# A change to a kernel

A Trainium2 kernel in Tile. Each change is traced through the code before it is run; then its result is given, and at the end why.

## The inputs

From the reference program:

~~~python
D_MODEL = 1024
BATCH = 1
SEQ = 512
DEPTH = 2
DEC_BATCH = 8
DEC_SEQ = 8
PAST_LEN = 2048
PAGE_SIZE = 128
N_A_LAYERS = DEPTH // 2
N_B_LAYERS = DEPTH - N_A_LAYERS
EXPAND = 2
D_INNER = EXPAND * D_MODEL
A_HEAD_K = 128
A_HEADS = D_INNER // A_HEAD_K
A_HEAD_V = D_INNER // A_HEADS
A_CHUNK = 32
B_HEAD_DIM = 64
B_HEADS = D_INNER // B_HEAD_DIM
B_KV_HEADS = B_HEADS // 8
B_GROUP = B_HEADS // B_KV_HEADS
WINDOW = 128
KV_WIDTH = 2 * B_KV_HEADS * B_HEAD_DIM
EPS = 1e-6
F32 = jnp.float32
kernel_name = 'yoco_hgrn2_swa_sink_step'
_drawn_inputs = setup_inputs
def setup_inputs(seed: int = 0) -> dict:
    key = jax.random.key(seed)
    ks = jax.random.split(key, 17)
    nrm = lambda k, shape, s=1.0: s * jax.random.normal(k, shape, F32)
    wb = min(WINDOW, PAST_LEN)
    return {
        'x_prompt': nrm(ks[0], (BATCH, SEQ, D_MODEL)),
        'x_sample': nrm(ks[1], (DEC_BATCH, DEC_SEQ, D_MODEL)),
        'state_hgrn': nrm(ks[2], (N_A_LAYERS, DEC_BATCH, A_HEADS, A_HEAD_K, A_HEAD_V), 0.3),
        'cache_kv_window': nrm(ks[3], (DEC_BATCH, wb, 2, B_KV_HEADS, B_HEAD_DIM)),
        'w_in_a': nrm(ks[4], (N_A_LAYERS, D_MODEL, 4 * D_INNER), D_MODEL ** -0.5),
        'w_out_a': nrm(ks[5], (N_A_LAYERS, D_INNER, D_MODEL), D_INNER ** -0.5),
        'norm_a': 1.0 + nrm(ks[6], (N_A_LAYERS, D_MODEL), 0.02),
        'onorm_a': 1.0 + nrm(ks[7], (N_A_LAYERS, A_HEAD_V), 0.02),
        'lower_bounds_a': 1.0 + nrm(ks[8], (N_A_LAYERS, D_INNER), 0.5),
        'norm_kv': 1.0 + nrm(ks[9], (D_MODEL,), 0.02),
        'w_kv': nrm(ks[10], (D_MODEL, KV_WIDTH), D_MODEL ** -0.5),
        'w_in_b': nrm(ks[11], (N_B_LAYERS, D_MODEL, 2 * D_INNER), D_MODEL ** -0.5),
        'w_out_b': nrm(ks[12], (N_B_LAYERS, D_INNER, D_MODEL), D_INNER ** -0.5),
        'norm_b': 1.0 + nrm(ks[13], (N_B_LAYERS, D_MODEL), 0.02),
        'sinks_b': nrm(ks[14], (N_B_LAYERS, B_HEADS)),
        'norm_f': 1.0 + nrm(ks[15], (D_MODEL,), 0.02),
    }
def setup_inputs(seed=0):
    import zlib
    import numpy as np
    out = dict(_drawn_inputs(seed))
    spreads = {}
    factors = {'state_hgrn': 2.936,
     'onorm_a': 5.14,
     'norm_kv': 2.845,
     'norm_b': 8.0,
     'sinks_b': 7.788,
     'norm_f': 2.846}
    for name, (base, spread) in spreads.items():
        noise = np.random.default_rng([zlib.crc32(name.encode()), seed]).standard_normal(out[name].shape)
        drawn = base * np.exp(spread * noise) if base else spread * noise
        out[name] = jnp.asarray(drawn.astype(out[name].dtype))
    for name, factor in factors.items():
        out[name] = (out[name] * factor).astype(out[name].dtype)
    return out
~~~

## The kernel

This version passes the check below. Parts that the changes do not touch are left out, as marked.

~~~python
import math
from contextlib import ExitStack
import concourse.bass as bass
import concourse.tile as tile
from concourse import mybir
from concourse._compat import with_exitstack
from concourse.masks import make_identity
F32 = mybir.dt.float32
F32R = mybir.dt.float32r
I32 = mybir.dt.int32
U8 = mybir.dt.uint8
AF = mybir.ActivationFunctionType
ALU = mybir.AluOpType
PSUM = bass.MemoryType.PSUM
P = 128
D = 1024
KT = D // P
LP = 512
DB = 8
DL = 8
LS = DB * DL
T = LP + LS
HN = T // 2
DI = 2048
NH = 16
NC = LP // P
NHB = 32
HD = 64
NG = 4
EPS = 1e-6
# ... lines 31 to 36 stand in the diff
    return bass.AP(
        tensor=a.tensor,
        offset=a.offset + p0 * pd[0] + off,
        ap=[[pd[0], pd[1] if np_ is None else np_]] + [list(d) for d in dims],
    )
@with_exitstack
def yoco_kernel(
    ctx: ExitStack,
# ... lines 45 to 66 left out
    kvw_sample,
):
    nc = tc.nc
    act, dve, pool, pe, sp = nc.scalar, nc.vector, nc.gpsimd, nc.tensor, nc.sync
    act.preload_act_table_set("natural_log_exp_and_others")
# ... lines 72 to 83 stand in the diff
    dve.memset(ones, 1.0)
    eps_c = cst.tile([P, 1], F32, name="eps_c")
    dve.memset(eps_c, EPS)
    vecs = cst.tile([64, P], F32, name="vecs")
    dve.memset(vecs, 0.0)
    row = 0
    vcol = {}
    for name, ap, n in (
        ("norm_a", norm_a.rearrange("o (k p) -> (o k) p", p=P), KT),
        ("norm_kv", norm_kv.rearrange("(k p) -> k p", p=P), KT),
        ("norm_b", norm_b.rearrange("o (k p) -> (o k) p", p=P), KT),
        ("norm_f", norm_f.rearrange("(k p) -> k p", p=P), KT),
# ... lines 96 to 105 left out
    def vec(name, i):
        r, _ = vcol[name]
# ... lines 108 to 119 left out
    lndf = cst.tile([P, NH], F32, name="lndf")
# ... lines 121 to 138 left out
    with tc.tile_pool(name="mtp", bufs=1) as mtp:
# ... lines 140 to 155 left out
    bmask = cst.tile([P, DB], F32, name="bmask")
    bi = cst.tile([P, DB], I32, name="bi")
    pool.iota(bi, [[0, DB]], base=0, channel_multiplier=1)
    dve.tensor_scalar(bi, bi, 63, None, ALU.bitwise_and)
    dve.tensor_scalar(bi, bi, 3, None, ALU.logical_shift_right)
    dve.tensor_tensor(bmask, bi, ti[:, :DB], ALU.is_equal)
# ... lines 162 to 176 stand in the diff
        for n, (k, w, x) in enumerate(terms):
            for j in js:
                pe.matmul(
                    pm[:, j, :HN],
                    w[:, k * width + c0 : k * width + c0 + P],
                    x(k, j),
                    start=n == 0,
                    stop=n == len(terms) - 1,
                )
    def xview(t):
        return lambda k, j: t[:, k, j * HN : (j + 1) * HN]
    def ps2(pm):
        return pm[:, :, :HN]
    def s2(t):
        return t.rearrange("p (j n) -> p j n", j=2)
    with tc.tile_pool(name="start", bufs=1) as stp:
# ... lines 193 to 198 left out
        for i in range(5):
            n = P if i < 4 else LS
            xt = stp.tile([P, D], F32, name=f"xt{i}")
            src = x_prompt[0, i * P : (i + 1) * P, :] if i < 4 else x_sample.rearrange("b t d -> (b t) d")
# ... lines 203 to 208 left out
        act.activation(rst, ssq, AF.Ln, bias=eps_c, scale=1.0 / D)
        act.activation(rst, rst, AF.Exp, scale=-0.5)
        for k in range(KT):
            pt = misc(f"pt0_{k}")
# ... lines 213 to 215 left out
        pt = misc("pt0_s")
# ... lines 217 to 219 left out
        pb = main("pb0")
        diag = stp.tile([P, 5, P], F32, name="diag")
        for i in range(5):
            n = P if i < 4 else LS
            dve.tensor_scalar(diag[:n, i, :n], ident[:n, :n], rst[:n, i : i + 1], None, ALU.mult)
            pe.matmul(
                pb[:, i // 4, (i % 4) * P : (i % 4) * P + n], ones[:n, :], diag[:n, i, :n], start=True, stop=True
            )
        dve.tensor_copy(rbc[:, :LP], pb[:, 0, :])
        dve.tensor_copy(rbc[:, LP:], pb[:, 1, :LS])
        for k in range(KT):
            u = tmp0[k % 2]
# ... lines 232 to 282 stand in the diff
        r = slice(j * HN, (j + 1) * HN)
        for k in range(0, KT, 2):
            sq = pool_.tile([P, 2, HN], F32, tag="nsq", name=f"nsq_{name}{j}_{k}", bufs=2)
            act.activation(sq, hT[:, k : k + 2, r], AF.Square)
            for c in range(2):
                pe.matmul(pss[:, :HN], ones, sq[:, c, :], start=k + c == 0, stop=k + c == KT - 1)
        rt = pool_.tile([P, HN], F32, tag="nr", name=f"nr_{name}{j}", bufs=2)
        act.activation(rt, pss[:, :HN], AF.Ln, bias=eps_c, scale=1.0 / D)
        act.activation(rt, rt, AF.Exp, scale=-0.5)
        return rt
    def scaled(rt, gname, hi, lo, pool_, j):
        r = slice(j * HN, (j + 1) * HN)
# ... lines 295 to 299 left out
    with ExitStack() as actx:
        wk = actx.enter_context(tc.tile_pool(name="wk", bufs=1))
        ogp = actx.enter_context(tc.tile_pool(name="ogp", bufs=5))
        per = actx.enter_context(tc.tile_pool(name="per", bufs=1))
# ... lines 304 to 311 left out
        for i in range(2):
# ... lines 313 to 324 left out
            OFF.append(per.tile([P, 2, NC, 4], F32, name=f"OFF{i}"))
        def tt(name, tag="t", bufs=5):
            return wk.tile([P, T], F32, tag=tag, name=name, bufs=bufs)
        def log1pexp(ps, name):
            l = tt(f"l{name}")
            act.activation(s2(l), ps2(ps), AF.Abs)
            act.activation(l, l, AF.Exp, scale=-1.0)
            act.activation(l, l, AF.Ln, bias=1.0)
            return l
        def silu_arg(ps, name):
            l = log1pexp(ps, name)
            dve.scalar_tensor_tensor(s2(l), ps2(ps), 0.0, s2(l), ALU.min, ALU.subtract)
            act.activation(l, l, AF.Exp)
            return l
        def weights_in(h, part):
            c = part * DI + h * P
            return split_weights(w_in_a[0, :, c : c + P].rearrange("(k p) c -> p k c", p=P), f"a{h}_{part}")
        def head_main(h):
            st = {}
            KQ = wk.tile([P, 2, T], F32, tag="KQ", name=f"KQ{h}", bufs=2)
            NB = wk.tile([P, 2, T], F32, tag="NB", name=f"NB{h}", bufs=2)
            st["KQ"], st["NB"] = KQ, NB
# ... lines 347 to 358 stand in the diff
            lf = tt(f"lf{h}", tag="lf", bufs=1)
            dve.tensor_add(lf, l, ka)
            X = Xs[h % 2]
            X4 = X.rearrange("p (n j) -> p n j", j=4)
            L4 = lf.rearrange("p (n j) -> p n j", j=4)
            dve.tensor_scalar(X4[:, :, 2:4], L4[:, :, 2:4], -CLAMP, None, ALU.max)
            dve.tensor_add(X4[:, :, 3:4], X4[:, :, 3:4], X4[:, :, 2:3])
            dve.tensor_scalar(X4[:, :, 0:1], L4[:, :, 1:2], -1.0, CLAMP, ALU.mult, ALU.min)
            dve.tensor_tensor_scan(NB[:, 1, :], rmask, lf, 0.0, ALU.mult, ALU.add)
# ... lines 368 to 381 stand in the diff
            vt = wk.tile([P, NC, P], F32, tag="vt", name=f"vt{h}", bufs=2)
            act.copy(vt.rearrange("p c e -> p (c e)"), pvt)
            pvs = misc(f"pvs{h}")
            pe.transpose(pvs[:, 0:P], iT[:, LP:], ident)
            vsh = wk.tile([P, P], F32R, tag="vsh", name=f"vsh{h}", bufs=1)
            vsl = wk.tile([P, P], F32R, tag="vsl", name=f"vsl{h}", bufs=1)
            vs = wk.tile([LS, P], F32, tag="vs", name=f"vs{h}", bufs=2)
            act.copy(vsh, pvs[:, 0:P])
            act.copy(vs, pvs[:LS, 0:P])
            dve.tensor_tensor(vsl, pvs[:, 0:P], vsh.bitcast(F32), ALU.subtract)
            vbs = []
            for half in range(2):
                vb = []
                for nm, vv in (("h", vsh), ("l", vsl)):
                    t = wk.tile([P, 4, P], F32R, tag=f"vb{nm}{half}", name=f"vb{nm}{half}_{h}", bufs=1)
                    pool.tensor_tensor(
                        t,
                        view(vv.bitcast(F32), [[0, 4], [1, P]]),
                        view(bmask, [[1, 4], [0, P]], off=4 * half),
                        ALU.mult,
                    )
                    vb.append(t)
                vbs.append(vb)
            st["v"] = vt, vs, vbs
            w = weights_in(h, 3)
# ... lines 407 to 414 stand in the diff
            return view(t.rearrange("p a n -> p (a n)"), [[2 * h, nblk], [T + h, 2], [1, h]])
        def lref(t, h, nblk):
            return view(t.rearrange("p a n -> p (a n)"), [[2 * h, nblk], [T, 2], [0, h]], off=h - 1)
        def flat(t, h, nblk):
            return t[:, : 2 * h * nblk].rearrange("p (n s j) -> p n s j", s=2, j=h)
        def head_rec(h, st):
            KQ, NB, sg = st["KQ"], st["NB"], st["sg"]
            vt, vs, vbs = st["v"]
# ... lines 423 to 484 left out
            KL = wk.tile([P, 2, T], F32, tag="KL", name=f"KL{h}", bufs=1)
# ... lines 486 to 491 left out
            for c in range(NC):
                c0 = c * P
# ... lines 494 to 512 left out
            for hh, mu in ((8, m8u), (4, m4u), (0, mlu)):
                pl = misc(f"pl{hh}_{h}")
                for c in range(NC):
                    c0 = c * P
                    if hh:
                        lt, rt = Gs[hh][:, c0 : c0 + P], Gs[hh][:, c0 : c0 + P]
                    else:
                        lt, rt = KL[:, 0, c0 : c0 + P], KL[:, 1, c0 : c0 + P]
# ... lines 521 to 546 left out
            ks = wk.tile([P, P], F32R, tag="ks", name=f"ks{h}", bufs=1)
# ... lines 548 to 568 left out
            po = misc(f"poT{h}")
# ... lines 570 to 624 left out
            act.activation(sq, sq, AF.Exp, scale=-0.5)
            dve.scalar_tensor_tensor(osb, osb, vec("onorm", 0), sq, ALU.mult, ALU.mult)
            dve.tensor_mul(osb, osb, sg)
            oh = ogp.tile([P, T], F32R, tag="oh", name=f"oh{h}")
            ol = ogp.tile([P, T], F32R, tag="ol", name=f"ol{h}")
            act.copy(oh, osb)
            dve.tensor_tensor(ol, osb, oh.bitcast(F32), ALU.subtract)
            return oh, ol
        outs = []
        st = head_main(0)
        for h in range(NH):
            outs.append(head_rec(h, st))
# ... lines 637 to 646 stand in the diff
        dve.tensor_tensor(amask[:, 0, :], ti, si, ALU.is_lt)
        dve.tensor_tensor(amask[:, 1, :], ti, si, ALU.is_gt)
        dve.tensor_scalar(amask, amask, NEG, None, ALU.mult)
        smask = per.tile([P, 4, 192], F32, name="smask")
        tmpb = tc.tile_pool(name="tmpb", bufs=1)
# ... lines 652 to 655 left out
        for bp in range(1, 4):
            dve.tensor_copy(smask[:, bp, :P], smask[:, 0, :P])
# ... lines 658 to 665 left out
        for bp in range(4):
# ... lines 667 to 673 left out
        snk = per.tile([P, NHB], F32, name="snk")
        sp.dma_start(snk, bass.AP(tensor=sinks_b.tensor, offset=sinks_b.offset, ap=[[0, P], [1, NHB]]))
        nsnk = per.tile([P, NHB], F32, name="nsnk")
        dve.tensor_scalar(nsnk, snk, -1.0, None, ALU.mult)
        snr = per.tile([P, NG], F32, name="snr")
        nsnr = per.tile([P, NG], F32, name="nsnr")
# ... lines 680 to 683 left out
        dve.tensor_tensor(smk8, ph8, ti[:, :8], ALU.is_equal)
        s8 = per.tile([P, NG, 8], F32, name="s8")
        dve.tensor_tensor(s8, snk.rearrange("p (g h) -> p g h", h=8), view(smk8, [[0, NG], [1, 8]]), ALU.mult)
        dve.tensor_reduce(snr, s8, mybir.AxisListType.X, ALU.add)
# ... lines 688 to 694 stand in the diff
            kcT = per.tile([P, DB, P], F32, tag="kcT", name=f"kcT{c}", bufs=1)
            for b2 in range(2):
                pt = misc(f"pkc{c}_{b2}")
                for q in range(4):
                    pe.transpose(pt[:, q * P : (q + 1) * P], ck[:, b2 * 4 + q, :], ident)
                act.copy(kcT[:, 4 * b2 : 4 * b2 + 4, :], pt.rearrange("p (b s) -> p b s", b=4))
            return kcT, cv
        cache = load_cache(0)
# ... lines 703 to 705 left out
        KDh = per.tile([P, NG, LP], F32R, name="KDh")
        KDl = per.tile([P, NG, LP], F32R, name="KDl")
        Vh = per.tile([P, NC, 576], F32R, name="Vh")
        Vl = per.tile([P, NC, 576], F32R, name="Vl")
        for t in (Vh, Vl):
# ... lines 711 to 713 left out
        with tc.tile_pool(name="kvx", bufs=1) as kvx:
            kvo = kvx.tile([P, 512], F32, name="kvo")
            kvs = kvx.tile([LS, 512], F32, name="kvs")
            khi = kvx.tile([P, KT, T], F32R, name="khi")
            klo = kvx.tile([P, KT, T], F32R, name="klo")
            rts = []
            for j in range(2):
# ... lines 721 to 740 stand in the diff
                        r0 = slice(64 * gi, 64 * gi + 64)
                        for s in range(2):
                            o0 = slice(64 * s, 64 * s + 64)
                            act.copy(KDh[o0, g, :], kf[r0, :LP])
                        same, other = r0, slice(64 - 64 * gi, 128 - 64 * gi)
                        for o0 in (same, other):
                            dve.tensor_tensor(KDl[o0, g, :], kf[r0, :LP], KDh[r0, g, :].bitcast(F32), ALU.subtract)
                    act.copy(kS[:, c, :], kf[:, LP:])
                    pt = misc(f"pkw{c}")
                    pe.transpose(pt[:, :P], kf[:, LP - P : LP], ident)
                    pe.transpose(pt[:LS, P : 2 * P], kf[:, LP:], ident)
                    dve.tensor_copy(kvo[:, c * P : (c + 1) * P], pt[:, :P])
                    dve.tensor_copy(kvs[:, c * P : (c + 1) * P], pt[:LS, P : 2 * P])
                else:
                    g0 = 2 * (c - 2)
                    pt = misc(f"pvw{c}")
# ... lines 757 to 759 left out
                    for gi in range(2):
                        act.copy(Vh[:, :, (g0 + gi) * P + 64 : (g0 + gi + 1) * P], pt4[:, :, gi, :])
                        dve.tensor_tensor(
                            Vl[:, :, (g0 + gi) * P + 64 : (g0 + gi + 1) * P], pt4[:, :, gi, :], Vh[:, :, (g0 + gi) * P + 64 : (g0 + gi + 1) * P].bitcast(F32), ALU.subtract
                        )
                    dve.tensor_copy(kvo[:, c * P : (c + 1) * P], pt[:, 3 * P :])
                    pt2 = misc(f"pvs{c}")
                    pe.transpose(pt2[:LS, :P], kf[:, LP:], ident)
# ... lines 768 to 770 left out
            for bb in range(DB):
                sp.dma_start(co[bb, P - DL :, :], kvs[bb * DL : (bb + 1) * DL, :])
            for j in range(2):
                scaled(rts[j], "norm_b", xhi, xlo, kvx, j)
# ... lines 775 to 852 stand in the diff
                    bb = 2 * bp + e
                    rows = slice(64 * e, 64 * e + 64)
                    q = Qs[gr, bb, :, :].rearrange("p h i -> p (h i)")
                    pe.matmul(ps[rows, :P], q, kcT[gr, bb, :], start=True, stop=True)
                    pe.matmul(ps[rows, P:192], q, kS[gr, g // 2, :], start=True, stop=True)
                Pt = ab.tile([P, 192], F32, tag="Ps", name=f"P{nm}", bufs=2)
                st = ab.tile([P, 4], F32, tag="sts", name=f"st{nm}", bufs=2)
                dve.tensor_tensor_reduce(
                    Pt, ps[:, :192], smask[:, bp, :], 0.125, NEG, ALU.add, ALU.max, accum_out=st[:, 0:1]
                )
                dve.scalar_tensor_tensor(st[:, 0:1], st[:, 0:1], -1.0, nsnr[:, g : g + 1], ALU.mult, ALU.min)
                act.activation(st[:, 1:2], snr[:, g : g + 1], AF.Exp, bias=st[:, 0:1])
                act.activation(Pt, Pt, AF.Exp, bias=st[:, 0:1], accum_out=st[:, 2:3])
# ... lines 866 to 871 stand in the diff
                pT = ab.tile([P, 2, P], F32, tag="pT", name=f"pT{nm}", bufs=2)
                act.copy(pT[:, 0, :], pt[:, :P])
                act.copy(pT[:LS, 1, :], pt[:LS, P : 2 * P])
                for e in range(2):
                    bb = 2 * bp + e
                    o = po[:64, bb * 64 : bb * 64 + 64]
                    cs = slice(64 * (g % 2), 64 * (g % 2) + 64)
                    pe.matmul(o, cv[:, bb, cs], pT[:, 0, 64 * e : 64 * e + 64], start=True, stop=False)
# ... lines 880 to 885 stand in the diff
                    oS[64 * par : 64 * par + 64, :, :].rearrange("p m (b i) -> p m b i", i=8),
# ... lines 887 to 892 stand in the diff
            sgt = ab.tile([P, 2, LP], F32, tag="sgt", name=f"sgt{g}_{pp}", bufs=2)
# ... lines 894 to 964 stand in the diff
            r = slice(j * HN, (j + 1) * HN)
            rt = feature_norm("f", fp, j)
            for k in range(KT):
                dve.scalar_tensor_tensor(hT[:, k, r], hT[:, k, r], vec("norm_f", k), rt, ALU.mult, ALU.mult)
        for i in range(5):
            n = P if i < 4 else LS
            yt = fp.tile([P, D], F32, tag="yt", name=f"yt{i}", bufs=2)
            for half in range(2):
                pt = misc(f"py{i}_{half}")
                for q in range(4):
                    k = half * 4 + q
# ... lines 976 to 1005 left out
def kernel(**inputs):
# ... lines 1007 to 1013 left out
    for name in _INS:
        a = _np.ascontiguousarray(inputs[name])
        arrays[f"in_{name}_dram"] = a
        args.append(nc.dram_tensor(f"in_{name}_dram", a.shape, _mybir.dt.from_np(a.dtype), kind="ExternalInput").ap())
    for i, (shape, dtype) in enumerate(_OUTS):
        dt = _mybir.dt.from_np(_np.dtype(dtype))
        args.append(nc.dram_tensor(f"out_{i}_dram", shape, dt, kind="ExternalOutput").ap())
# ... lines 1021 to 1024 left out
~~~

## The check

Each version is built for the chip and then run in the instruction-level simulator with its race detector on. The run must end, and the outputs must be finite and agree with the reference within bounds. A version can fail by a data race, a semaphore race, a deadlock, NaN or inf, wrong values, a read of memory that it has not written, or a refusal by the build. The simulator fills memory that was never written with NaN and refuses most reads of bytes that still belong to an earlier tile. Tile gives a tile its slot at its first write; tiles of one tag take their slots in the order in which the code first writes them, while other ready work may be reordered; a deadlock over slots is found when the kernel is built.

## Change 1, to the kernel above

~~~diff
--- before.py
+++ after.py
@@ -31,6 +31,9 @@
 NEG = -1e30
 CLAMP = 28.0
 TINY = 2.0 ** -62
+LO_DVE = 3
+EARLY = 600
+BOOST = 800
 def view(t, dims, off=0, p0=0, np_=None):
     a = t if isinstance(t, bass.AP) else t[:, :]
     pd = a.ap[0]
@@ -72,12 +75,17 @@
     cst = ctx.enter_context(tc.tile_pool(name="cst", bufs=1))
     wts = ctx.enter_context(tc.tile_pool(name="wts", bufs=2))
     res = ctx.enter_context(tc.tile_pool(name="res", bufs=1))
-    psm = ctx.enter_context(tc.tile_pool(name="psm", bufs=2, space=PSUM))
-    psx = ctx.enter_context(tc.tile_pool(name="psx", bufs=4, space=PSUM))
+    pactx = ctx.enter_context(ExitStack())
+    ps = {
+        "m": pactx.enter_context(tc.tile_pool(name="psm", bufs=2, space=PSUM)),
+        "x": pactx.enter_context(tc.tile_pool(name="psx", bufs=4, space=PSUM)),
+    }
     def misc(name):
-        return psx.tile([P, 512], F32, tag="x", name=name)
+        return ps["x"].tile([P, 512], F32, tag="x", name=name)
     def main(name):
-        return psm.tile([P, 2, 512], F32, tag="m", name=name)
+        return ps["m"].tile([P, 2, 512], F32, tag="m", name=name)
+    def half(name):
+        return ps["m"].tile([P, 512], F32, tag="m", name=name)
     ident = cst.tile([P, P], F32, name="ident")
     make_identity(nc, ident)
     ones = cst.tile([P, P], F32, name="ones")
@@ -162,15 +170,30 @@
     hT = res.tile([P, KT, T], F32, name="hT")
     xhi = res.tile([P, KT, T], F32R, name="xhi")
     xlo = res.tile([P, KT, T], F32R, name="xlo")
+    def early():
+        return tc.high_priority(offset=EARLY)
     def split_weights(src, name):
         n = src.shape[1] * src.shape[2]
-        raw = wts.tile([P, 1024], F32, tag="raw", name=f"raw_{name}")
+        raw = wts.tile([P, 1024], F32, tag="raw", name=f"raw_{name}", bufs=3)
         sp.dma_start(raw[:, :n].rearrange("p (a c) -> p a c", a=src.shape[1]), src)
         hi = wts.tile([P, 1024], F32R, tag="whi", name=f"whi_{name}")
         lo = wts.tile([P, 1024], F32R, tag="wlo", name=f"wlo_{name}")
         act.copy(hi[:, :n], raw[:, :n])
-        pool.tensor_tensor(lo[:, :n], raw[:, :n], hi[:, :n].bitcast(F32), ALU.subtract)
+        c = n * LO_DVE // 8
+        for eng, r in ((dve, slice(0, c)), (pool, slice(c, n))):
+            if r.start < r.stop:
+                eng.tensor_tensor(lo[:, r], raw[:, r], hi[:, r].bitcast(F32), ALU.subtract)
         return hi, lo
+    def product_half(pm, whi, wlo, x, j, width=P, c0=0, nk=KT):
+        terms = [(k, w, i) for w, i in ((whi, 0), (whi, 1), (wlo, 0)) for k in range(nk)]
+        for n, (k, w, i) in enumerate(terms):
+            pe.matmul(
+                pm[:, :HN],
+                w[:, k * width + c0 : k * width + c0 + P],
+                x(k)[i][:, j * HN : (j + 1) * HN],
+                start=n == 0,
+                stop=n == len(terms) - 1,
+            )
     def product(pm, whi, wlo, xh, xl, width=P, c0=0, js=(0, 1), kts=range(KT)):
         kts = list(kts)
         terms = [(k, w, x) for w, x in ((whi, xh), (whi, xl), (wlo, xh)) for k in kts]
@@ -232,51 +255,53 @@
             dve.scalar_tensor_tensor(u, hT[:, k, :], vec("norm_a", k), rbc, ALU.mult, ALU.mult)
             act.copy(xhi[:, k, :], u)
             dve.tensor_tensor(xlo[:, k, :], u, xhi[:, k, :].bitcast(F32), ALU.subtract)
-    def out_product(w_out, k0, oh, ol):
-        nk = len(oh)
+    def out_product(w_out, k0, ogs, halves=False):
+        nk = len(ogs)
         wd = 256 if nk > 2 else 512
         for mc in range(D // wd):
             src = w_out[0, k0 * P : (k0 + nk) * P, mc * wd : (mc + 1) * wd].rearrange("(k p) c -> p k c", p=P)
             whi, wlo = split_weights(src, f"o{k0}_{mc}")
             for c in range(wd // P):
                 m = mc * (wd // P) + c
+                if halves:
+                    for j in range(2):
+                        pm = half(f"po{k0}_{m}_{j}")
+                        product_half(pm, whi, wlo, lambda k: ogs[k], j, wd, c * P, nk)
+                        h1 = hT[:, m, j * HN : (j + 1) * HN]
+                        with early():
+                            dve.tensor_add(h1, h1, pm[:, :HN])
+                    continue
                 pm = main(f"po{k0}_{m}")
                 product(
                     pm,
                     whi,
                     wlo,
-                    lambda k, j: oh[k][:, j * HN : (j + 1) * HN],
-                    lambda k, j: ol[k][:, j * HN : (j + 1) * HN],
+                    lambda k, j: ogs[k][0][:, j * HN : (j + 1) * HN],
+                    lambda k, j: ogs[k][1][:, j * HN : (j + 1) * HN],
                     width=wd,
                     c0=c * P,
                     kts=range(nk),
                 )
                 h2 = s2(hT[:, m, :])
-                dve.tensor_add(h2, h2, ps2(pm))
-    def out_last(w_out, k0, oh, ol, after):
-        nk = len(oh)
+                with early():
+                    dve.tensor_add(h2, h2, ps2(pm))
+    def out_last(w_out, k0, ogs, after):
+        nk = len(ogs)
         wd = 1024 // nk
         ws = []
-        for mc in range(D // wd):
+        def load(mc):
             src = w_out[0, k0 * P : (k0 + nk) * P, mc * wd : (mc + 1) * wd].rearrange("(k p) c -> p k c", p=P)
-            ws.append(split_weights(src, f"o{k0}_{mc}"))
+            return split_weights(src, f"o{k0}_{mc}")
         for j in range(2):
-            r = slice(j * HN, (j + 1) * HN)
-            for m0 in range(0, KT, 2):
-                pm = main(f"pz{k0}_{j}_{m0}")
-                for c in range(2):
-                    m = m0 + c
-                    whi, wlo = ws[m * P // wd]
-                    terms = [(k, w, x) for w, x in ((whi, oh), (whi, ol), (wlo, oh)) for k in range(nk)]
-                    for n, (k, w, x) in enumerate(terms):
-                        pe.matmul(
-                            pm[:, c, :HN],
-                            w[:, k * wd + m * P % wd : k * wd + m * P % wd + P],
-                            x[k][:, r],
-                            start=n == 0,
-                            stop=n == len(terms) - 1,
-                        )
-                dve.tensor_add(hT[:, m0 : m0 + 2, r], hT[:, m0 : m0 + 2, r], ps2(pm))
+            for m in range(KT):
+                if m * P % wd == 0 and (nk > 2 or j == 0):
+                    ws.append(load(m * P // wd))
+                pm = half(f"pz{k0}_{j}_{m}")
+                w = ws[-1] if nk > 2 else ws[m * P // wd]
+                product_half(pm, *w, lambda k: ogs[k], j, wd, m * P % wd, nk)
+                h1 = hT[:, m, j * HN : (j + 1) * HN]
+                with early():
+                    dve.tensor_add(h1, h1, pm[:, :HN])
             after(j)
     def feature_norm(name, pool_, j):
         pss = misc(f"ss_{name}{j}")
@@ -347,12 +372,14 @@
             w = weights_in(h, 1)
             pf = main(f"pf{h}")
             product(pf, *w, xview(xhi), xview(xlo))
-            l = log1pexp(pf, f"f{h}")
-            ka = tt(f"ka{h}")
-            dve.scalar_tensor_tensor(s2(ka), ps2(pf), 0.0, s2(l), ALU.max, ALU.add)
+            with early():
+                l = log1pexp(pf, f"f{h}")
+                ka = tt(f"ka{h}")
+                dve.scalar_tensor_tensor(s2(ka), ps2(pf), 0.0, s2(l), ALU.max, ALU.add)
             act.activation(KQ[:, 0, :], ka, AF.Exp, bias=ln1m[:, h : h + 1], scale=-1.0)
-            dve.scalar_tensor_tensor(s2(l), ps2(pf), 0.0, s2(l), ALU.min, ALU.subtract)
-            act.activation(ka, l, AF.Abs, bias=lndf[:, h : h + 1])
+            with early():
+                dve.scalar_tensor_tensor(s2(l), ps2(pf), 0.0, s2(l), ALU.min, ALU.subtract)
+                act.activation(ka, l, AF.Abs, bias=lndf[:, h : h + 1])
             act.activation(ka, ka, AF.Exp, scale=-1.0)
             act.activation(ka, ka, AF.Ln, bias=1.0)
             dve.tensor_scalar(l, l, ln1m[:, h : h + 1], lnlb[:, h : h + 1], ALU.add, ALU.max)
@@ -368,14 +395,16 @@
             w = weights_in(h, 0)
             pq = main(f"pq{h}")
             product(pq, *w, xview(xhi), xview(xlo))
-            l = silu_arg(pq, f"q{h}")
-            dve.scalar_tensor_tensor(s2(KQ[:, 1, :]), ps2(pq), P ** -0.5, s2(l), ALU.mult, ALU.mult)
+            with early():
+                l = silu_arg(pq, f"q{h}")
+                dve.scalar_tensor_tensor(s2(KQ[:, 1, :]), ps2(pq), P ** -0.5, s2(l), ALU.mult, ALU.mult)
             w = weights_in(h, 2)
             pi = main(f"pi{h}")
             product(pi, *w, xview(xhi), xview(xlo))
             iT = wk.tile([P, T + LS], F32, tag="iT", name=f"iT{h}", bufs=1)
-            act.copy(s2(iT[:, :T]), ps2(pi))
-            dve.tensor_copy(iT[:, T:], pi[:, 1, LP - HN : HN])
+            with early():
+                act.copy(s2(iT[:, :T]), ps2(pi))
+                dve.tensor_copy(iT[:, T:], pi[:, 1, LP - HN : HN])
             pvt = misc(f"pvt{h}")
             for c in range(NC):
                 pe.transpose(pvt[:, c * P : (c + 1) * P], iT[:, c * P : (c + 1) * P], ident)
@@ -407,8 +436,9 @@
             pg = main(f"pg{h}")
             product(pg, *w, xview(xhi), xview(xlo))
             sg = tt(f"sg{h}", tag="sg", bufs=2)
-            l = silu_arg(pg, f"g{h}")
-            dve.tensor_mul(s2(sg), ps2(pg), s2(l))
+            with early():
+                l = silu_arg(pg, f"g{h}")
+                dve.tensor_mul(s2(sg), ps2(pg), s2(l))
             st["sg"] = sg
             return st
         def lvl(t, h, nblk):
@@ -637,10 +667,13 @@
             if h + 1 < NH:
                 st = head_main(h + 1)
             if h % 4 == 3 and h + 1 < NH:
-                out_product(w_out_a, h - 3, [o[0] for o in outs], [o[1] for o in outs])
+                out_product(w_out_a, h - 3, outs)
                 outs = []
-        out_product(w_out_a, NH - 4, [o[0] for o in outs[:3]], [o[1] for o in outs[:3]])
-        out_last(w_out_a, NH - 1, [outs[3][0]], [outs[3][1]], lambda j: None)
+        out_product(w_out_a, NH - 4, outs[:3])
+        pactx.close()
+        ps["m"] = ctx.enter_context(tc.tile_pool(name="psmb", bufs=3, space=PSUM))
+        ps["x"] = ctx.enter_context(tc.tile_pool(name="psxb", bufs=5, space=PSUM))
+        out_last(w_out_a, NH - 1, outs[3:], lambda j: None)
     with ExitStack() as bctx:
         per = bctx.enter_context(tc.tile_pool(name="perb", bufs=1))
         amask = per.tile([P, 2, P], F32, name="amask")
@@ -688,7 +721,7 @@
         dve.tensor_scalar(nsnr, snr, -1.0, None, ALU.mult)
         ckv = cache_kv_window.rearrange("b s k g d -> s b k (g d)")
         def load_cache(c):
-            ck = wts.tile([P, 1024], F32, tag="raw", name=f"ck{c}").rearrange("p (b n) -> p b n", b=DB)
+            ck = wts.tile([P, 1024], F32, tag="raw", name=f"ck{c}", bufs=3).rearrange("p (b n) -> p b n", b=DB)
             sp.dma_start(ck, ckv[:, :, 0, c * P : (c + 1) * P])
             cv = per.tile([P, DB, P], F32, tag="cv", name=f"cv{c}", bufs=1)
             sp.dma_start(cv, ckv[:, :, 1, c * P : (c + 1) * P])
@@ -721,20 +754,18 @@
                 rts.append(feature_norm("b", kvx, j))
                 scaled(rts[j], "norm_kv", khi, klo, kvx, j)
             kvw = [w_kv[:, c * P : (c + 1) * P].rearrange("(k p) c -> p k c", p=P) for c in range(4)]
-            ws = [split_weights(kvw[c], f"kv{c}") for c in range(2)]
-            pms = [main(f"pkv{c}") for c in range(2)]
-            for j in range(2):
-                for c in range(2):
-                    product(pms[c], *ws[c], xview(khi), xview(klo), js=(j,))
+            kfs = []
+            for c0 in range(0, 4, 2):
+                ws = [split_weights(kvw[c], f"kv{c}") for c in (c0, c0 + 1)]
+                kf = [kvx.tile([P, T], F32, tag=f"kf{c % 2}", name=f"kf{c}", bufs=2) for c in (c0, c0 + 1)]
+                for j in range(2):
+                    for c in range(2):
+                        pm = half(f"pkv{c0 + c}_{j}")
+                        product_half(pm, *ws[c], lambda k: (khi[:, k, :], klo[:, k, :]), j)
+                        act.copy(kf[c][:, j * HN : (j + 1) * HN], pm[:, :HN])
+                kfs += kf
             for c in range(4):
-                if c < 2:
-                    pm = pms[c]
-                else:
-                    w = split_weights(kvw[c], f"kv{c}")
-                    pm = main(f"pkv{c}")
-                    product(pm, *w, xview(khi), xview(klo))
-                kf = kvx.tile([P, T], F32, tag="kf", name=f"kf{c}", bufs=2)
-                act.copy(s2(kf), ps2(pm))
+                kf = kfs[c]
                 if c < 2:
                     for gi in range(2):
                         g = 2 * c + gi
@@ -775,78 +806,83 @@
         actx = bctx.enter_context(ExitStack())
         ab = actx.enter_context(tc.tile_pool(name="ab", bufs=1))
         ogp = actx.enter_context(tc.tile_pool(name="ogb", bufs=4))
-        def attend(g, pp, QS, sgt):
-            for n in range(NC):
-                nm = f"{g}_{pp}_{n}"
-                k0 = 1 if n == 0 else 0
-                wd = 2 - k0
-                Pt = ab.tile([P, 4, 2, P], F32, tag="P", name=f"P{nm}", bufs=2)
-                st = ab.tile([P, 16], F32, tag="st", name=f"st{nm}", bufs=3)
-                for pr in range(2):
-                    ps = misc(f"sc{nm}_{pr}").rearrange("p (h b s) -> p h b s", h=2, b=2)
-                    for par in range(2):
-                        a = pr * 2 + par
-                        o = ps[:, par, k0:, :]
-                        ks = slice((n - 1 + k0) * P, (n + 1) * P)
-                        lt = QS[pr][par][:, n * P : (n + 1) * P]
-                        pe.matmul(o, lt, KDh[:, g, ks], start=True, stop=False)
-                        pe.matmul(o, lt, KDl[:, g, ks], start=False, stop=True)
-                        dve.tensor_tensor_reduce(
-                            Pt[:, a, k0:, :],
-                            o,
-                            amask[:, k0:, :],
-                            0.125,
-                            NEG,
-                            ALU.add,
-                            ALU.max,
-                            accum_out=st[:, a : a + 1],
+        def scores(g, pp, n, QS):
+            nm = f"{g}_{pp}_{n}"
+            k0 = 1 if n == 0 else 0
+            Pt = ab.tile([P, 4, 2, P], F32, tag="P", name=f"P{nm}", bufs=2)
+            st = ab.tile([P, 16], F32, tag="st", name=f"st{nm}", bufs=3)
+            for pr in range(2):
+                sc = misc(f"sc{nm}_{pr}").rearrange("p (h b s) -> p h b s", h=2, b=2)
+                for par in range(2):
+                    a = pr * 2 + par
+                    o = sc[:, par, k0:, :]
+                    ks = slice((n - 1 + k0) * P, (n + 1) * P)
+                    lt = QS[pr][par][:, n * P : (n + 1) * P]
+                    pe.matmul(o, lt, KDh[:, g, ks], start=True, stop=False)
+                    pe.matmul(o, lt, KDl[:, g, ks], start=False, stop=True)
+                    dve.tensor_tensor_reduce(
+                        Pt[:, a, k0:, :],
+                        o,
+                        amask[:, k0:, :],
+                        0.125,
+                        NEG,
+                        ALU.add,
+                        ALU.max,
+                        accum_out=st[:, a : a + 1],
+                    )
+            hs = slice(8 * g + 4 * pp, 8 * g + 4 * pp + 4)
+            mx, es, sm = st[:, 0:4], st[:, 4:8], st[:, 8:12]
+            dve.scalar_tensor_tensor(mx, mx, -1.0, nsnk[:, hs], ALU.mult, ALU.min)
+            dve.tensor_add(es, snk[:, hs], mx)
+            act.activation(es, es, AF.Exp)
+            for a in range(4):
+                act.activation(
+                    Pt[:, a, k0:, :],
+                    Pt[:, a, k0:, :],
+                    AF.Exp,
+                    bias=st[:, a : a + 1],
+                    accum_out=st[:, 8 + a : 9 + a],
+                )
+            dve.tensor_add(sm, sm, es)
+            dve.reciprocal(sm, sm)
+            for a in range(4):
+                dve.tensor_scalar(Pt[:, a, k0:, :], Pt[:, a, k0:, :], st[:, 8 + a : 9 + a], None, ALU.mult)
+            return Pt
+        def weighted(g, pp, n, Pt, sgt):
+            nm = f"{g}_{pp}_{n}"
+            k0 = 1 if n == 0 else 0
+            parts = []
+            for kb in range(k0, 2):
+                pt = misc(f"ptr{nm}_{kb}")
+                for a in range(4):
+                    pr, par = a // 2, a % 2
+                    c0 = (par * 2 + pr) * P
+                    pe.transpose(pt[:, c0 : c0 + P], Pt[:, a, kb, :], ident)
+                ph = ab.tile([P, 512], F32R, tag="ph", name=f"ph{nm}_{kb}", bufs=2)
+                pl = ab.tile([P, 512], F32R, tag="pl", name=f"pl{nm}_{kb}", bufs=2)
+                act.copy(ph, pt)
+                dve.tensor_tensor(pl, pt, ph.bitcast(F32), ALU.subtract)
+                parts.append((kb, ph, pl))
+            pav = misc(f"pav{nm}")
+            for kb, ph, pl in parts:
+                blk = n - 1 + kb
+                for par in range(2):
+                    cols = slice(g * P + 64 - 64 * par, g * P + 192 - 64 * par)
+                    rs = slice(par * 256, par * 256 + 256)
+                    for q, (v, p_) in enumerate(((Vh, ph), (Vl, ph), (Vh, pl))):
+                        pe.matmul(
+                            pav[:, :256],
+                            v[:, blk, cols],
+                            p_[:, rs],
+                            start=kb == k0 and par == 0 and q == 0,
+                            stop=kb == 1 and par == 1 and q == 2,
                         )
-                hs = slice(8 * g + 4 * pp, 8 * g + 4 * pp + 4)
-                mx, es, sm = st[:, 0:4], st[:, 4:8], st[:, 8:12]
-                dve.scalar_tensor_tensor(mx, mx, -1.0, nsnk[:, hs], ALU.mult, ALU.min)
-                dve.tensor_add(es, snk[:, hs], mx)
-                act.activation(es, es, AF.Exp)
-                for a in range(4):
-                    act.activation(
-                        Pt[:, a, k0:, :],
-                        Pt[:, a, k0:, :],
-                        AF.Exp,
-                        bias=st[:, a : a + 1],
-                        accum_out=st[:, 8 + a : 9 + a],
-                    )
-                dve.tensor_add(sm, sm, es)
-                dve.reciprocal(sm, sm)
-                for a in range(4):
-                    dve.tensor_scalar(Pt[:, a, k0:, :], Pt[:, a, k0:, :], st[:, 8 + a : 9 + a], None, ALU.mult)
-                pav = misc(f"pav{nm}")
-                for kb in range(k0, 2):
-                    pt = misc(f"ptr{nm}_{kb}")
-                    for a in range(4):
-                        pr, par = a // 2, a % 2
-                        c0 = (par * 2 + pr) * P
-                        pe.transpose(pt[:, c0 : c0 + P], Pt[:, a, kb, :], ident)
-                    ph = ab.tile([P, 512], F32R, tag="ph", name=f"ph{nm}_{kb}", bufs=2)
-                    pl = ab.tile([P, 512], F32R, tag="pl", name=f"pl{nm}_{kb}", bufs=2)
-                    act.copy(ph, pt)
-                    dve.tensor_tensor(pl, pt, ph.bitcast(F32), ALU.subtract)
-                    blk = n - 1 + kb
-                    for par in range(2):
-                        cols = slice(g * P + 64 - 64 * par, g * P + 192 - 64 * par)
-                        rs = slice(par * 256, par * 256 + 256)
-                        for q, (v, p_) in enumerate(((Vh, ph), (Vl, ph), (Vh, pl))):
-                            pe.matmul(
-                                pav[:, :256],
-                                v[:, blk, cols],
-                                p_[:, rs],
-                                start=kb == k0 and par == 0 and q == 0,
-                                stop=kb == 1 and par == 1 and q == 2,
-                            )
-                r = slice(n * P, (n + 1) * P)
-                dve.tensor_mul(sgt[:, :, r], pav[:, :256].rearrange("p (a t) -> p a t", a=2), sgt[:, :, r])
+            r = slice(n * P, (n + 1) * P)
+            dve.tensor_mul(sgt[:, :, r], pav[:, :256].rearrange("p (a t) -> p a t", a=2), sgt[:, :, r])
         def attend_sample(g, Qs, kcT, cv):
             gr = slice(64 * (g % 2), 64 * (g % 2) + 64)
             po = misc(f"pso{g}")
-            for bp in range(4):
+            def first(bp):
                 nm = f"s{g}_{bp}"
                 ps = misc(f"sc{nm}")
                 for e in range(2):
@@ -866,6 +902,9 @@
                 dve.tensor_add(st[:, 2:3], st[:, 2:3], st[:, 1:2])
                 dve.reciprocal(st[:, 2:3], st[:, 2:3])
                 dve.tensor_scalar(Pt, Pt, st[:, 2:3], None, ALU.mult)
+                return Pt
+            def second(bp, Pt):
+                nm = f"s{g}_{bp}"
                 pt = misc(f"pt{nm}")
                 pe.transpose(pt[:, :P], Pt[:, :P], ident)
                 pe.transpose(pt[:LS, P : 2 * P], Pt[:, P:], ident)
@@ -880,6 +919,11 @@
                     pe.matmul(
                         o, vS[:, 64 * g : 64 * g + 64], pT[:LS, 1, 64 * e : 64 * e + 64], start=False, stop=True
                     )
+            pts = {0: first(0)}
+            for bp in range(4):
+                if bp < 3:
+                    pts[bp + 1] = first(bp + 1)
+                second(bp, pts.pop(bp))
             oS = ab.tile([P, 4, LS], F32, tag="oS", name=f"oS{g}", bufs=1)
             for par in range(2):
                 act.copy(
@@ -887,6 +931,8 @@
                     view(po[:64, :], [[16, 4], [64, 8], [1, 8]], off=8 * par),
                 )
             return oS
+        def bx(k):
+            return xhi[:, k, :], xlo[:, k, :]
         def queries(g, pp, Qs, sgS):
             gr = slice(64 * (g % 2), 64 * (g % 2) + 64)
             QS = []
@@ -894,71 +940,86 @@
             for pr in range(2):
                 m = 4 * g + 2 * pp + pr
                 w = split_weights(w_in_b[0, :, m * P : (m + 1) * P].rearrange("(k p) c -> p k c", p=P), f"bq{m}")
-                pm = main(f"pbq{m}")
-                product(pm, *w, xview(xhi), xview(xlo))
-                Q = []
-                for par in range(2):
-                    t = ab.tile([P, LP], F32R, tag=f"QS{pr}{par}", name=f"QS{m}_{par}", bufs=2)
-                    a = slice(64 * par, 64 * par + 64)
-                    o = slice(64 - 64 * par, 128 - 64 * par)
-                    for j, w_ in ((0, HN), (1, LP - HN)):
-                        cs = slice(j * HN, j * HN + w_)
-                        act.copy(t[a, cs], pm[a, j, :w_])
-                        dve.tensor_tensor(t[o, cs], pm[a, j, :w_], t[a, cs].bitcast(F32), ALU.subtract)
-                    Q.append(t)
-                    dve.tensor_copy(
-                        Qs[gr, :, 4 * pp + 2 * pr + par, :], pm[a, 1, LP - HN : HN].rearrange("p (b i) -> p b i", i=8)
-                    )
+                Q = [ab.tile([P, LP], F32R, tag=f"QS{pr}{par}", name=f"QS{m}_{par}", bufs=2) for par in range(2)]
+                for j in range(2):
+                    pm = half(f"pbq{m}_{j}")
+                    product_half(pm, *w, bx, j)
+                    n = min(HN, LP - j * HN)
+                    cs = slice(j * HN, j * HN + n)
+                    with early():
+                        for par in range(2):
+                            a = slice(64 * par, 64 * par + 64)
+                            o = slice(64 - 64 * par, 128 - 64 * par)
+                            act.copy(Q[par][a, cs], pm[a, :n])
+                            dve.tensor_tensor(Q[par][o, cs], pm[a, :n], Q[par][a, cs].bitcast(F32), ALU.subtract)
+                            if j == 1:
+                                dve.tensor_copy(
+                                    Qs[gr, :, 4 * pp + 2 * pr + par, :],
+                                    pm[a, n:HN].rearrange("p (b i) -> p b i", i=8),
+                                )
                 QS.append(Q)
                 c = DI + m * P
                 w = split_weights(w_in_b[0, :, c : c + P].rearrange("(k p) c -> p k c", p=P), f"bg{m}")
-                pm = main(f"pbg{m}")
-                product(pm, *w, xview(xhi), xview(xlo))
-                l = ab.tile([P, T], F32, tag="lb", name=f"lb{m}", bufs=2)
-                act.activation(s2(l), ps2(pm), AF.Abs)
-                act.activation(l, l, AF.Exp, scale=-1.0)
-                act.activation(l, l, AF.Ln, bias=1.0)
-                dve.scalar_tensor_tensor(s2(l), ps2(pm), 0.0, s2(l), ALU.min, ALU.subtract)
-                act.activation(l, l, AF.Exp)
-                dve.tensor_mul(sgt[:, pr, :HN], pm[:, 0, :HN], l[:, :HN])
-                dve.tensor_mul(sgt[:, pr, HN:], pm[:, 1, : LP - HN], l[:, HN:LP])
-                dve.tensor_mul(sgS[:, 2 * pp + pr, :], pm[:, 1, LP - HN : HN], l[:, LP:])
+                for j in range(2):
+                    pm = half(f"pbg{m}_{j}")
+                    product_half(pm, *w, bx, j)
+                    n = min(HN, LP - j * HN)
+                    with early():
+                        act.copy(sgt[:, pr, j * HN : j * HN + n], pm[:, :n])
+                        if j == 1:
+                            dve.tensor_copy(sgS[:, 2 * pp + pr, :], pm[:, n:HN])
+            silu(sgt, ab.tile([P, 2, LP], F32, tag="lb", name=f"lb{g}_{pp}", bufs=1))
+            if pp == 1:
+                silu(sgS, ab.tile([P, 4, LS], F32, tag="oS", name=f"lbs{g}", bufs=1))
             return QS, sgt
+        def silu(x, l):
+            act.activation(l, x, AF.Abs)
+            act.activation(l, l, AF.Exp, scale=-1.0)
+            act.activation(l, l, AF.Ln, bias=1.0)
+            dve.scalar_tensor_tensor(l, x, 0.0, l, ALU.min, ALU.subtract)
+            act.activation(l, l, AF.Exp)
+            dve.tensor_mul(x, x, l)
         def new_group(g):
             Qs = ab.tile([P, DB, 8, DL], F32, tag="Qs", name=f"Qs{g}", bufs=2)
             sgS = ab.tile([P, 4, LS], F32, tag="sgS", name=f"sgS{g}", bufs=2)
             return Qs, sgS
-        grp = new_group(0)
-        cur = queries(0, 0, *grp)
-        heads = []
-        for i in range(2 * NG):
-            g, pp = i // 2, i % 2
-            QS, sgt = cur
-            attend(g, pp, QS, sgt)
+        def split_out(heads, g, pp, sgt):
             for pr in range(2):
                 oh = ogp.tile([P, T], F32R, tag="oh", name=f"ohb{g}_{pp}_{pr}")
                 ol = ogp.tile([P, T], F32R, tag="ol", name=f"olb{g}_{pp}_{pr}")
                 act.copy(oh[:, :LP], sgt[:, pr, :])
                 dve.tensor_tensor(ol[:, :LP], sgt[:, pr, :], oh[:, :LP].bitcast(F32), ALU.subtract)
                 heads.append((oh, ol))
-            if pp == 1:
-                Qs, sgS = grp
-                oS = attend_sample(g, Qs, *cache)
-                dve.tensor_mul(oS, oS, sgS)
-                for q, (oh, ol) in enumerate(heads):
-                    act.copy(oh[:, LP:], oS[:, q, :])
-                    dve.tensor_tensor(ol[:, LP:], oS[:, q, :], oh[:, LP:].bitcast(F32), ALU.subtract)
-                if g == 1:
-                    cache = load_cache(1)
+        def finish_sample(g, heads, Qs, sgS):
+            oS = attend_sample(g, Qs, *cache)
+            dve.tensor_mul(oS, oS, sgS)
+            for q, (oh, ol) in enumerate(heads):
+                act.copy(oh[:, LP:], oS[:, q, :])
+                dve.tensor_tensor(ol[:, LP:], oS[:, q, :], oh[:, LP:].bitcast(F32), ALU.subtract)
+        grps = [new_group(0)]
+        units = [queries(0, 0, *grps[0])]
+        heads = []
+        for i in range(2 * NG):
+            g, pp = i // 2, i % 2
             if i + 1 < 2 * NG:
                 if pp == 1:
-                    grp = new_group(g + 1)
-                cur = queries((i + 1) // 2, (i + 1) % 2, *grp)
-            if pp == 1 and g + 1 < NG:
-                out_product(w_out_b, 4 * g, [h[0] for h in heads], [h[1] for h in heads])
-                heads = []
-        out_product(w_out_b, 4 * NG - 4, [h[0] for h in heads[:2]], [h[1] for h in heads[:2]])
-        out_last(w_out_b, 4 * NG - 2, [h[0] for h in heads[2:]], [h[1] for h in heads[2:]], lambda j: None)
+                    grps.append(new_group(g + 1))
+                units.append(queries((i + 1) // 2, (i + 1) % 2, *grps[(i + 1) // 2]))
+            if i >= 2:
+                out_product(w_out_b, 2 * (i - 2), heads[2 * (i - 2) : 2 * (i - 2) + 2], True)
+            with tc.high_priority(offset=BOOST):
+                QS, sgt = units[i]
+                Ps = {0: scores(g, pp, 0, QS)}
+                for n in range(NC):
+                    if n + 1 < NC:
+                        Ps[n + 1] = scores(g, pp, n + 1, QS)
+                    weighted(g, pp, n, Ps.pop(n), sgt)
+                split_out(heads, g, pp, sgt)
+                if pp == 1:
+                    finish_sample(g, heads[4 * g :], *grps[g])
+                    if g == 1:
+                        cache = load_cache(1)
+        out_last(w_out_b, 4 * NG - 4, heads[4 * NG - 4 :], lambda j: None)
         actx.close()
         fp = bctx.enter_context(tc.tile_pool(name="fp", bufs=1))
         for j in range(2):
~~~

### Trace

1. Hunks in order.
- Constants `LO_DVE = 3`, `EARLY`, `BOOST`.
- `psm` and `psx` move into `pactx`; `half` takes [128, 512] tiles of tag "m".
- `raw` gets bufs=3; the `lo` subtract splits between dve and pool; `early` and `product_half` are new.
- `out_product` takes pairs and a `halves` mode; `out_last` loads weights inside the loop.
- `head_main`: `early()` wrappers.
- End of layer A: `pactx.close()`, `psmb` (3), `psxb` (5).
- `ck` bufs=3.
- KV products by halves into tags kf0, kf1.
- `attend` splits into `scores` and `weighted`; `attend_sample` into `first` and `second`.
- `queries` by halves; `silu` scratch on tags "lb" and "oS".
- Main loop: `queries` one unit ahead, `out_product` two units behind, `ogb` still 4 slots.

2. PSUM banks. Layer A holds 2×2 + 4 = 8. After the close, `half` is 2 KiB, so 3 + 5 = 8. Does layer B still call `main`? `out_last` and `out_product(..., True)` use `half`, as do KV and `queries`. `out_product(w_out_a, NH - 4, outs[:3])` uses `main` but precedes the close. The name `half` is a loop variable only inside `head_main` and `head_rec` (local) and in the final `yt` loop, after its last call. `attend_sample.first` binds `ps` locally. The new pools are opened on `ctx` while `actx` pools remain open; whether the builder checks that order is not printed.

3. Weight split. n = 1024 gives c = 384: dve writes 0:384, pool 384:1024, all SBUF. With nk = 3, wd = 256, n = 768, c = 288. Both ranges together cover `lo[:, :n]`. The dve inputs both start at partition 0, and both follow `act.copy(hi...)` by data.

4. `out_last`. Layer A: nk = 1, wd = 1024, one load at j = 0, m = 0, `ws[0]` for all m. Layer B: nk = 4, wd = 256, loads at m = 0, 2, 4, 6 for each j, `ws[-1]`, columns k·256 + {0, 128} + 128 ≤ 1024. Each weight tile is consumed before the load two places later, so two slots of whi suffice.

5. KV. Four `kf` tiles in two tags of two slots each: all can live together. j = 0 writes 0:288 and j = 1 writes 288:576, so `kf[:, LP:]` is written before it is read.

6. `queries`. j = 0: n = 288, cs = 0:288. j = 1: n = min(288, 224) = 224, cs = 288:512, and `pm[a, 224:288]` gives the 64 sample columns. `sgt` is fully written for both pr before `silu`; `sgS` rows 0 to 3 are written by pp = 1. QS and sgt hold units i and i+1 in two slots. `scores(n+1)` before `weighted(n)` holds two `P` tiles in two slots; `weighted` holds two ph and two pl, in two slots each. `attend_sample` holds `po` plus transient banks among five.

7. Tag "oS", one slot. Write order by trip: i = 0 `lbs0`; i = 1 `oS0`; i = 2 `lbs1` (from `queries(1, 1)`); i = 3 `oS1`. Does `lbs1` wait on something later? It waits for the readers of `oS0`, the copies into heads 0 to 3 at i = 1. Those precede it, so this ring follows the code order.

8. Tag "oh" in `ogb`, `bufs=4`. Heads 0, 1 are written at i = 0 and heads 2, 3 at i = 1; `finish_sample` then fills their columns `LP:`. At i = 2, `out_product(w_out_b, 0, heads[0:2], True)` frees two slots, and `split_out` writes heads 4, 5. At i = 3 heads 2, 3 are read and heads 6, 7 written, then `finish_sample(1, heads[4:], ...)` covers four tiles. At i = 4 heads 4, 5 are read with their sample columns written at i = 3. At i = 7 heads 10, 11 are read, 14, 15 written; `out_last` takes 12 to 15. Rows: k0 = 0, 2, ..., 10, then 12 to 15, each once. Never more than four are live, and each slot is freed by lines earlier in the code.

9. Can the boost turn step 8 into a cycle? The body of trip i gets priority over `out_product`, yet `act.copy(oh[:, :LP], ...)` needs the slot that `out_product` frees. Does that product need anything the body holds? It needs whi/wlo slots, freed by `queries(i+1)` matmuls; those need "m" banks, freed by copies into QS and `sgt` of unit i+1. Those slots belonged to unit i−1, whose readers, `scores`, `weighted` and `split_out` at trip i−1, wait on no product later than that of trip i−1. The body uses "x" banks, the product "m" banks. At i = 1, `queries(1, 0)` writes Qs1 and sgS1 in the second slots. At i = 3, Qs2 reuses the slot of Qs0, released at i = 1. The chain always points backwards.

10. Shared tags with `load_cache(1)`. It is called at i = 3, after `finish_sample(1)`; `cv` and `kcT` have one slot, whose readers are `attend_sample(0)` and `(1)`. `ck1` takes a `raw` slot in tag order, before the weights of trip 4, and is released by transposes that need an "x" bank and `ident` only. The `kcT1` copies keep a bank while waiting for `attend_sample(1)`. With hoisting, `pkc1_0` and `pkc1_1` are still first written after all "x" tiles of `attend_sample(1)`, by tag order, so they cannot starve it. `finish_sample` reads `cache` from the enclosing function at call time: cache 0 for g = 0, 1, cache 1 for g = 2, 3.

11. Accumulation. `pav` has `start` on its first matmul only, and the transposes go to other banks. In `po`, each bb group is started and stopped within `second`; `first(bp + 1)` writes a different tile. The Trainium skill, PSUM — Partial Sum Buffer, says a starting matmul clears bits and not data, so finished columns of `po` survive.

12. SBUF. Layer A gains one `raw` slot, 4096 bytes per partition. During `kvx`: raw +4096, kf 2×2304 to 4×2304, +4608. In `ab`, "lb" goes from 2×2304 to 4096. Most layer A tiles are left out, so the total cannot be formed.

13. Weighing. No printed line gives a certain fault. The possible ones, by rank: a build refusal over SBUF growth or pool order (steps 2, 12); a slot cycle under the boost (step 9). The riskiest new access is the write of heads 4, 5 into reused `oh` slots, closed by `out_product(w_out_b, 2 * (i - 2), ...)` standing before the body and reading only heads of earlier trips. The version is expected to pass.

Verdict before the run: it passes the check (chance of passing: 66 in 100).

### Result

The version passed the check.

## Why change 1 passed

A near version read memory that it had not written, or went out of bounds:

~~~text
RuntimeError: Attempt to read data for sbuf tensor ohb3_0_0_13760 (id: 1434) accessed memory that's potentially conflicting with
  - ohb2_0_0_12384 (line 984, id: 1318)
~~~

From that version to this one (the hunks that bear on the fault; 2 others are left out):

~~~diff
--- before.py
+++ after.py
@@ -993,32 +997,28 @@
                 act.copy(oh[:, LP:], oS[:, q, :])
                 dve.tensor_tensor(ol[:, LP:], oS[:, q, :], oh[:, LP:].bitcast(F32), ALU.subtract)
-        grp = new_group(0)
-        cur = queries(0, 0, *grp)
-        Ps = {0: scores(0, 0, 0, cur[0])}
+        grps = [new_group(0)]
+        units = [queries(0, 0, *grps[0])]
         heads = []
         for i in range(2 * NG):
             g, pp = i // 2, i % 2
-            QS, sgt = cur
-            for n in range(NC):
-                if n + 1 < NC:
-                    Ps[n + 1] = scores(g, pp, n + 1, QS)
-                weighted(g, pp, n, Ps.pop(n), sgt)
-            split_out(heads, g, pp, sgt)
-            old = grp
             if i + 1 < 2 * NG:
                 if pp == 1:
-                    grp = new_group(g + 1)
-                cur = queries((i + 1) // 2, (i + 1) % 2, *grp)
-                Ps = {0: scores((i + 1) // 2, (i + 1) % 2, 0, cur[0])}
-            if pp == 1:
-                if g == NG - 1:
-                    out_product(w_out_b, 4 * g, heads[:2], True)
-                finish_sample(g, heads, *old)
-                if g == 1:
-                    cache = load_cache(1)
-                if g < NG - 1:
-                    out_product(w_out_b, 4 * g, heads, True)
-                    heads = []
-        out_last(w_out_b, 4 * NG - 2, heads[2:], lambda j: None)
+                    grps.append(new_group(g + 1))
+                units.append(queries((i + 1) // 2, (i + 1) % 2, *grps[(i + 1) // 2]))
+            if i >= 2:
+                out_product(w_out_b, 2 * (i - 2), heads[2 * (i - 2) : 2 * (i - 2) + 2], True)
+            with tc.high_priority(offset=BOOST):
+                QS, sgt = units[i]
+                Ps = {0: scores(g, pp, 0, QS)}
+                for n in range(NC):
+                    if n + 1 < NC:
+                        Ps[n + 1] = scores(g, pp, n + 1, QS)
+                    weighted(g, pp, n, Ps.pop(n), sgt)
+                split_out(heads, g, pp, sgt)
+                if pp == 1:
+                    finish_sample(g, heads[4 * g :], *grps[g])
+                    if g == 1:
+                        cache = load_cache(1)
+        out_last(w_out_b, 4 * NG - 4, heads[4 * NG - 4 :], lambda j: None)
         actx.close()
         fp = bctx.enter_context(tc.tile_pool(name="fp", bufs=1))
~~~

The place most at risk is tag "oh" in `ogb`, `bufs=4`, whose tiles are written in two parts. `split_out` writes `oh[:, :LP]`, `finish_sample` writes `oh[:, LP:]`, and `product_half` with j = 1 reads columns 288:576, which include the sample columns 512:576. The rule comes from the check: most reads of bytes that still belong to an earlier tile are refused.

The near version ran `out_product(w_out_b, 4 * g, heads[:2], True)` at `g == NG - 1`, ahead of `finish_sample(g, heads, *old)`. There `heads[0]` is `ohb3_0_0`, whose sample columns had not yet been written. The message names that tile and `ohb2_0_0`, written four tiles earlier on the same tag, the earlier tile to which those bytes still belonged. On a chip the last group's sample outputs would likely be wrong (not run).

In this version `out_product(w_out_b, 2 * (i - 2), heads[2 * (i - 2) : 2 * (i - 2) + 2], True)` lags two trips. Trip i reads the heads of unit i − 2. Their sample columns were filled at trip i − 1 for even i and at trip i − 2 for odd i. Heads 12 to 15 go to `out_last(w_out_b, 4 * NG - 4, ...)` after the loop, when `finish_sample` of group 3 has filled them.

The trace in hindsight. Step 8 decided it. It ran the `oh` ring trip by trip and checked that heads 4, 5, read at i = 4, had their sample columns written at i = 3. Step 13 named slot reuse as the riskiest access, while the near version broke on the read of `oh[:, LP:]`, which step 8 had covered. Steps 2 and 12 rested on left-out lines, and the build accepted both the pool order and the SBUF growth. The pass also settles the slot cycle under `BOOST` from step 9 and the "oS" ring from step 7.

To carry over. When a loop is reordered around tiles that two functions fill in separate column ranges, list for each consumer the columns it reads, and confirm that both writers precede it on every trip, including a specially handled last one.
